# A change to a kernel

A Trainium2 kernel in Tile. Each change is traced through the code before it is run; then its result is given, and at the end why.

## The inputs

From the reference program:

~~~python
D_MODEL = 1024
BATCH = 1
SEQ = 1024
DEPTH = 1
CTX_LEN = 256
GRID_W = 64
N_MOD = 6
D_FF = 4 * D_MODEL
CHUNK = 64
NORM_EPS = 1e-6
HY_C = D_MODEL // 4
HY_ORDER = 2
HY_SHORT = 3
HY_EMB = 33
HY_FH = 64
HY_DECAY_TARGET = 1e-2
HY_FAST_PCT = 0.3
HY_SLOW_PCT = 1.5
GLA_H = 4
GLA_VW = 3 * D_MODEL // 8
GLA_KW = GLA_VW // 2
GLA_DK = GLA_KW // GLA_H
GLA_DV = GLA_VW // GLA_H
GLA_RANK = 16
GLA_TAU = 16.0
GDN_H = 4
GDN_W = 3 * D_MODEL // 8
GDN_D = GDN_W // GDN_H
GDN_SHORT = 7
D_MIX = HY_C + GLA_VW + GDN_W
HY_IN = 3 * HY_C
GLA_IN = 2 * GLA_KW + 2 * GLA_VW + 2 * GLA_RANK
GDN_IN = 4 * GDN_W + 4 * GDN_H
IN_SIZES = (HY_IN, GLA_IN, GDN_IN)
N_IN = HY_IN + GLA_IN + GDN_IN
kernel_name = 'hybrid_hyena_gla_gdn_prefix_dit'
F32 = jnp.float32
_drawn_inputs = setup_inputs
def setup_inputs(seed: int = 0) -> dict:
    key = jax.random.key(seed)
    ks = iter(jax.random.split(key, 32))
    nrm = lambda shape, std: std * jax.random.normal(next(ks), shape, F32)
    dt = jnp.exp(jax.random.uniform(next(ks), (DEPTH, 2, GDN_H), F32, math.log(1e-3), math.log(1e-1)))
    return {
        'x': nrm((BATCH, SEQ, D_MODEL), 1.0),
        'c': nrm((BATCH, D_MODEL), 1.0),
        'ctx': nrm((BATCH, CTX_LEN, D_MODEL), 1.0),
        'c_ctx': nrm((D_MODEL,), 1.0),
        'norm1_g': 1.0 + nrm((DEPTH, D_MODEL), 0.05),
        'norm2_g': 1.0 + nrm((DEPTH, D_MODEL), 0.05),
        'w_mod': nrm((DEPTH, D_MODEL, N_MOD * D_MODEL), D_MODEL ** -0.5),
        'b_mod': nrm((DEPTH, N_MOD * D_MODEL), 0.02),
        'w_in': nrm((DEPTH, D_MODEL, N_IN), D_MODEL ** -0.5),
        'w_out': nrm((DEPTH, D_MIX, D_MODEL), D_MIX ** -0.5),
        'hy_conv_w': nrm((DEPTH, HY_SHORT, HY_IN), HY_SHORT ** -0.5),
        'hy_conv_b': nrm((DEPTH, HY_IN), 0.02),
        'hy_f_w1': nrm((DEPTH, HY_EMB, HY_FH), HY_EMB ** -0.5),
        'hy_f_b1': nrm((DEPTH, HY_FH), 0.02),
        'hy_f_w2': nrm((DEPTH, HY_FH, HY_FH), HY_FH ** -0.5),
        'hy_f_b2': nrm((DEPTH, HY_FH), 0.02),
        'hy_f_w3': nrm((DEPTH, HY_FH, HY_ORDER * 2 * HY_C), 0.05 * HY_FH ** -0.5),
        'hy_sin_freq': 1.0 + nrm((DEPTH, 2, HY_FH), 0.05),
        'hy_d': nrm((DEPTH, HY_ORDER, HY_C), 1.0),
        'gla_w_a2': nrm((DEPTH, 2, GLA_RANK, GLA_KW), GLA_RANK ** -0.5),
        'gla_b_a': nrm((DEPTH, 2, GLA_KW), 0.02),
        'gla_norm_g': 1.0 + nrm((DEPTH, GLA_DV), 0.05),
        'gdn_conv_w': nrm((DEPTH, GDN_SHORT, 3 * GDN_W), GDN_SHORT ** -0.5),
        'gdn_a_log': jnp.log(jax.random.uniform(next(ks), (DEPTH, 2, GDN_H), F32, 1.0, 16.0)),
        'gdn_dt_bias': dt + jnp.log(-jnp.expm1(-dt)),
        'gdn_norm_g': 1.0 + nrm((DEPTH, GDN_D), 0.05),
        'w_mlp1': nrm((DEPTH, D_MODEL, D_FF), D_MODEL ** -0.5),
        'w_mlp2': nrm((DEPTH, D_FF, D_MODEL), D_FF ** -0.5),
        'final_norm_g': 1.0 + nrm((D_MODEL,), 0.05),
    }
def setup_inputs(seed=0):
    import zlib
    import numpy as np
    out = dict(_drawn_inputs(seed))
    spreads = {}
    factors = {'hy_conv_b': 2.95,
     'hy_sin_freq': 2.868,
     'gla_b_a': 8.0,
     'gla_norm_g': 5.043,
     'gdn_norm_g': 4.804,
     'hy_f_b2': 3.681}
    for name, (base, spread) in spreads.items():
        noise = np.random.default_rng([zlib.crc32(name.encode()), seed]).standard_normal(out[name].shape)
        drawn = base * np.exp(spread * noise) if base else spread * noise
        out[name] = __import__('jax').numpy.asarray(drawn.astype(out[name].dtype))
    for name, factor in factors.items():
        out[name] = (out[name] * factor).astype(out[name].dtype)
    return out
~~~

## The kernel

This version passes the check below. Parts that the changes do not touch are left out, as marked.

~~~python
import math
from contextlib import ExitStack, contextmanager
import numpy as np
import concourse.bass as bass
from concourse import mybir
F32 = mybir.dt.float32
F32R = mybir.dt.float32r
I32 = mybir.dt.int32
AF = mybir.ActivationFunctionType
ALU = mybir.AluOpType
PSUM = bass.MemoryType.PSUM
DRAM = bass.MemoryType.DRAM
ADD, SUB, MUL, MIN, MAX = ALU.add, ALU.subtract, ALU.mult, ALU.min, ALU.max
D = 1024
L = 1024
# ... lines 16 to 18 left out
_VC = {}
# ... lines 20 to 27 left out
PIX = {n: i for i, n in enumerate(PIECES)}
# ... lines 29 to 47 left out
def consts():
# ... lines 49 to 64 left out
    for nm, a in (("fw", fw), ("iv", iv)):
        a = a.reshape(128, 2, 4, 512)[:, :, list(CLASSES)]
# ... lines 67 to 74 left out
    c["gmask"] = np.ascontiguousarray(np.tile(np.concatenate([g[:32, :, :32], g[32:, :, 32:]]), (2, 1, 1))).astype(np.float32)
# ... lines 76 to 93 left out
def layout(x, c, ctx, c_ctx, norm1_g, norm2_g, w_mod, b_mod, w_in, w_out, hy_conv_w, hy_conv_b, hy_f_w1, hy_f_b1, hy_f_w2, hy_f_b2,
# ... lines 95 to 97 left out
    A = {}
    pk = lambda v, k: np.ascontiguousarray(v.reshape(k, 128).T)
    A["xT"] = np.ascontiguousarray(x[0].T.reshape(8, 128, L))
    A["ctxT"] = np.ascontiguousarray(ctx[0].T.reshape(8, 128, CTX).transpose(1, 0, 2))
    A["cc"] = np.ascontiguousarray(np.stack([c[0].reshape(8, 128).T, c_ctx.reshape(8, 128).T], axis=-1))
    A["wmod"] = np.ascontiguousarray(w_mod[0].reshape(8, 128, 3, 2, 1024).transpose(2, 0, 3, 1, 4))
    W = w_in[0].reshape(8, 128, -1)
    win = np.zeros((len(PIECES), 128, 8, 128), f)
    for i, segs in enumerate(piece_cols()):
        for o, s, n in segs:
            win[i, :, :, o:o + n] = W[:, :, s:s + n].transpose(1, 0, 2)
    A["win"] = win.reshape(len(PIECES), 128, 1024)
    blocks = lambda t, n: np.ascontiguousarray(t.reshape(n, 2, 4, 128, 2, 512).transpose(0, 3, 1, 4, 2, 5)).reshape(n, 128, 2, 2, 2048)
    A["wout"] = blocks(w_out[0].reshape(8, 128, 8, 128).transpose(2, 1, 0, 3), 1)
    A["w1"] = blocks(w_mlp1[0].reshape(8, 128, 32, 128).transpose(2, 1, 0, 3), 4)
    A["w2"] = blocks(w_mlp2[0].reshape(4, 8, 128, 8, 128).transpose(0, 3, 2, 1, 4), 4)
    v = np.zeros((128, NV), f)
    def put(n, a, rows=slice(None)):
# ... lines 116 to 125 left out
    for hh in range(2):
        put("glaba", ba[:, :, hh, :].transpose(2, 0, 1).reshape(48, 4), slice(64 * hh, 64 * hh + 48))
# ... lines 128 to 130 left out
    for d in range(2):
        put("alog", gdn_a_log[0, d][:, None], slice(64 + 32 * d, 68 + 32 * d))
        put("dtb", gdn_dt_bias[0, d][:, None], slice(64 + 32 * d, 68 + 32 * d))
    put("fvec", np.stack([hy_f_b1[0], hy_f_b2[0], hy_sin_freq[0, 0], hy_sin_freq[0, 1]], axis=-1), slice(0, 64))
# ... lines 135 to 139 left out
    A["vecs"] = v
    A["fw1"] = np.ascontiguousarray(hy_f_w1[0])
    A["fw2"] = np.ascontiguousarray(hy_f_w2[0])
    A["fw3"] = np.ascontiguousarray(hy_f_w3[0])
# ... lines 144 to 146 left out
    A["wa2"] = wa.reshape(48, 2, 128)
    return A
# ... lines 149 to 164 left out
PSG = 3
# ... lines 166 to 177 left out
class Build:
    def __init__(self, tc, I, out, dbg=None):
        self.tc, self.nc, self.I, self.out, self.dbg = tc, tc.nc, I, out, dbg or {}
    def show(self, name, ap):
        if name in self.dbg:
            o = self.dbg[name]
            assert tuple(o.shape) == tuple(ap.shape), (name, o.shape, ap.shape)
            self.nc.sync.dma_start(o, ap)
    def mm(self, out, lhsT, rhs, start=True, stop=True, more=False):
        return self.nc.tensor.matmul(out, lhsT=lhsT, rhs=rhs, start=start, stop=stop, skip_group_check=more)
    def mm3(self, out, a, b, start, stop, more=False):
        self.mm(out, a[0], b[0], start, False, more)
        self.mm(out, a[0], b[1], False, False, more)
        self.mm(out, a[1], b[0], False, stop, more)
    def eng(self, key, i=0):
        return {"v": self.nc.vector, "p": self.nc.gpsimd, "a": self.nc.scalar}[ENG[key][i]]
    def copy(self, key, i, out, a):
        e = self.eng(key, i)
        (e.copy if ENG[key][i] == "a" else e.tensor_copy)(out, a)
    def twice(self, key, i, out, a):
        if ENG[key][i] == "a":
            self.nc.scalar.mul(out, a, 2.0)
        else:
            self.tt(out, a, a, ADD, self.eng(key, i))
# ... lines 202 to 206 left out
    def tt(self, out, a, b, op, eng=None):
        return (eng or self.nc.vector).tensor_tensor(out, a, b, op)
# ... lines 209 to 211 left out
        return (eng or self.nc.vector).tensor_scalar(out, a, s1, s2, op0=op0, op1=op1)
    def stt(self, out, a, s, b, op0, op1, eng=None):
        return (eng or self.nc.vector).scalar_tensor_tensor(out, a, s, b, op0=op0, op1=op1)
    def act(self, out, a, f, bias=0.0, scale=1.0):
        if not isinstance(bias, float) or bias == 0.0:
            return self.nc.scalar.activation(out, a, f, bias=bias, scale=scale)
        return self.nc.scalar.activation(out, a, f, bias=self.cst(bias)[:a.shape[0], :], scale=scale)
# ... lines 219 to 229 left out
    def vec(self, n, i=None, rows=slice(None)):
        o, w = _VC[n]
        return self.vecs[rows, o:o + w] if i is None else self.vecs[rows, o + i:o + i + 1]
    def transpose(self, out, in_):
        p0, p1 = in_.base_partition(), in_.base_partition() + in_.shape[0]
        self.nc.tensor.transpose(out, in_, self.ident[p0:p1, p0:p1])
    def split(self, hi, lo, src, he=None, le=None):
        if he is None:
            self.nc.scalar.copy(hi, src)
# ... lines 239 to 244 left out
    def load_w(self, src):
        nc = self.nc
        st = self.W.tile([128, 1024], F32, name="ws", bufs=self.ws)
# ... lines 248 to 252 left out
    def run(self):
        tc, nc = self.tc, self.nc
        self._cst, self.y, self.nT, self.nS, self.rooms = {}, [], 0, 0, {i: i - 9 for i in range(4)}
        with ExitStack() as es:
# ... lines 257 to 262 left out
            self.ones = self.cp.tile([128, 128], F32, name="ones")
            nc.gpsimd.memset(self.ones, 1.0)
            self.A1 = self.cp.tile([128, 8], F32, name="A1")
            self.A1c = self.cp.tile([128, 8], F32, name="A1c")
            self.A2 = self.cp.tile([128, 8], F32, name="A2")
            self.dram()
            def tp(name, bufs, right=False, **k):
                p = tc.tile_pool(reuse_waits="tile", name=name, bufs=bufs, side="right" if right else "left", **k)
# ... lines 271 to 277 stand in the diff
            self.psb, self.pss, self.psd = psb[1], pss[1], psd[1]
            p0 = tp("p0", 1, True)
            self.p0 = p0[1]
            self.filter_load()
            self.mod_start()
            self.norm_load()
            nc.sync.dma_start(self.fw3, self.I["fw3"])
# ... lines 285 to 288 left out
            for _ in self.mod_group(0, self.psb, "psb", self.W, ("wl", "wh")):
# ... lines 290 to 299 left out
            for n_ in SEQ[0].split():
                piece(n_)
                for _ in range(MODN):
                    next(mods, None)
            for _ in mods:
                pass
            close(mw, h, psm, pss, lv)
# ... lines 307 to 316 left out
            self.inverse_start(ia[1])
            dw = tp("dw", 1, True)
            dec = self.gla_decays(dw[1])
            rest = [dec[int(n)] if n.isdigit() else (lambda n=n: (self.gate_piece if n[1] == "g" else piece)(n)) for n in SEQ[2].split()]
            self.rounds([self.inverse([X[2 * i + j]["NT"] for j in range(2)], (ia, ib)[i][1], psi[1], f"psi{i}") for i in range(2)], rest, EVERY)
            close(psi, dw, ib, ia)
            close(psb, cv, w, act)
# ... lines 324 to 333 stand in the diff
            close(g, lv, pss)
            hp, w, nl, psl, pss = tp("hp", 1), tp("W2", 1), tp("nl", 1, True), ps("psl", 4, True), ps("psg", PSG, True)
            self.pss = pss[1]
            self.HP, self.W, self.N, self.psl = hp[1], w[1], nl[1], psl[1]
            gates = self.load_gates([self.HP.tile([128, L], F32, name=f"h{i}") for i in range(GF, GF + 3)], "dg")
            self.load_y(range(5))
            self.gates = gates
            self.y += gates
            self.gdn_loops(X)
            close(nl, n, pss, psl)
# ... lines 344 to 370 left out
    def mod_group(self, g, psum, pname, wpool, wnames):
        nc = self.nc
        ps = psum.tile([128, 512], F32, name=pname)
        for kt in range(8):
            for hf in range(2):
                w = wpool.tile([128, 1024], F32, name=wnames[hf])
                nc.sync.dma_start(w, self.I["wmod"][g, kt, hf])
                for q2 in range(2):
                    q = 2 * hf + q2
                    self.mm(ps[32 * q:32 * q + 32, :], self.cs32[:, kt, :], w[:, 512 * q2:512 * q2 + 512], kt == 0, kt == 7)
            yield
        ms = wpool.tile([128, 1024], F32, name=wnames[0])[:, :512]
        nc.scalar.copy(ms, ps)
# ... lines 384 to 387 left out
        o, _ = _VC["bmod"]
# ... lines 389 to 392 left out
    def mod_rest(self, psum, pool):
        for g in (1, 2):
            yield from self.mod_group(g, psum, "psd", pool, ("mw", "mw"))
        self.stt(self.A2, self.modT[:, 32:40, 0], 1.0, self.vec("n2"), ADD, MUL)
# ... lines 397 to 407 left out
    def filter_features(self):
# ... lines 409 to 415 left out
        def layer(w, src, bi, fi):
            h = P.tile([64, 1024], F32, name="fh", bufs=2)
            for hf in range(2):
                ps = self.psd.tile([128, 512], F32, name="psd")[:64, :]
                self.mm(ps, w, src[:, 512 * hf:512 * hf + 512])
                a = P.tile([128, 512], F32, name="hd", bufs=2)[:64, :]
                k = P.tile([128, 512], F32, name="hd", bufs=2)[:64, :]
                self.ts(a, ps, self.vec("fvec", bi, slice(0, 64)), ADD, self.vec("fvec", fi, slice(0, 64)), MUL)
# ... lines 424 to 432 left out
    def filters(self):
# ... lines 434 to 437 left out
        for i, op in enumerate((ADD, SUB)):
            self.tt(w3[:, :, i, :], v3[:, :, 0, :], v3[:, :, 1, :], op)
        T = {}
        for ri, r in enumerate(CLASSES):
            fw = []
            for i, k in enumerate("hl"):
# ... lines 444 to 448 left out
            for o in range(2):
                S = []
                for mt in range(2):
                    ps = self.pss.tile([128, 512], F32, name="pss")
                    self.mm(ps, hv[:, r, 128 * mt:128 * mt + 128], w3[:, o].rearrange("p d c -> p (d c)"))
                    hd = P.tile([128, 2, 256], F32, name="hd", bufs=2)
                    self.tt(hd, ps.rearrange("p (a b) -> p a b", a=2), dec[:, mt:mt + 1, :].broadcast_to([128, 2, 256]), MUL)
                    if r == 0 and mt == 0:
                        ps = self.pss.tile([128, 512], F32, name="pss")[0:1, 0:256]
                        self.mm(ps, hv[:, 0, 0:1], v3[:, o, 0, :])
                        for i in range(2):
                            self.tt(hd[0:1, i, :], ps, dec[0:1, 0, :], MUL)
                    S.append([P.tile([128, 2, 256], F32R, name="S" + k, bufs=2) for k in "hl"])
                    self.split(S[mt][0], S[mt][1], hd, le=self.eng("Sl", 4 * ri + 2 * o + mt))
                def spectrum(cs, sd):
                    ps = self.pss.tile([128, 512], F32, name="pss")
                    for kt in range(2):
                        for mt in range(2):
                            self.mm3(ps[:, 256 * kt:256 * kt + 256], (fw[0][:, kt, mt, cs, :], fw[1][:, kt, mt, cs, :]), (S[mt][0][:, sd, :], S[mt][1][:, sd, :]),
# ... lines 468 to 470 left out
                for cs, sd in ((0, 0), (1, 1)) if r % 2 == 0 else ((0, 0), (1, 1), (1, 0), (0, 1)):
                    ps = spectrum(cs, sd)
                    if r < 2:
                        T[o, r, cs, sd] = new()
                        nc.scalar.copy(T[o, r, cs, sd], ps)
# ... lines 476 to 481 left out
        for o in range(2):
            t = lambda *k: T[(o,) + k]
            for g, k, a, b, op in ((0, 0, t(0, 0, 0), t(1, 0, 0), ADD), (0, 1, t(0, 1, 1), t(1, 1, 1), ADD),
                                   (2, 0, t(2, 0, 0), t(1, 1, 0), SUB), (2, 1, t(2, 1, 1), t(1, 0, 1), ADD)):
                f = P.tile([128, 512], F32, name=("hd", "ft")[k], bufs=2)
                u = 8 * o + 4 * (g > 0) + 2 * k
                self.tt(f, a, b, op, self.eng("ft", u))
                self.tt(a, a, b, SUB if op == ADD else ADD, self.eng("ft", u + 1))
# ... lines 490 to 496 stand in the diff
        self.x = [tile("alo7"), tile("alo6")] + [self.lvt()[:, :L] for _ in range(4)]
        self.x += [self.CH.tile([128, L], F32, name="ch") for _ in range(2)]
        for k in range(8):
            (nc.scalar if k % 2 else nc.sync).dma_start(self.x[k], self.I["xT"][k])
        self.cx = [t[:, :L].rearrange("p (a b) -> p a b", b=CTX) for t in self.room]
        for i in range(2):
            nc.scalar.dma_start(self.cx[i], self.I["ctxT"][:, 4 * i:4 * i + 4, :])
    def norm_stats(self):
# ... lines 505 to 509 left out
        for a, b in ((0, 512), (512, 1024), (1024, 1280)):
            ps = self.pss.tile([128, 512], F32, name="pss")[:, :b - a]
            for k in range(8):
# ... lines 513 to 516 left out
                self.mm(ps, self.ones, sq, k == 0, k == 7)
# ... lines 518 to 520 left out
            if b == L:
                for k, x in enumerate(self.x):
                    self.tt(x, x, rl, MUL, self.eng("xr", k))
        for x in self.cx:
            self.tt(x, x, rc.unsqueeze(1).broadcast_to([128, 4, CTX]), MUL)
    def norm_apply(self):
        self.stt(self.A1, self.modT[:, 8:16, 0], 1.0, self.vec("n1"), ADD, MUL)
        self.stt(self.A1c, self.modT[:, 8:16, 1], 1.0, self.vec("n1"), ADD, MUL)
        self.hh, self.hl, self.chh, self.chl = [], [], [], []
        for k in range(8):
            self.ts(self.x[k], self.x[k], self.A1[:, k:k + 1], MUL, self.modT[:, k, 0:1], ADD)
            self.parts(self.x[k], self.act_pool, f"ahi{k}", f"alo{k}", 1, self.hh, self.hl, ENG["pl"][k] == "p")
# ... lines 533 to 537 left out
    def parts(self, x, pool, hname, lname, bufs, his, los, pool_lo):
        sh = list(x.shape)
# ... lines 540 to 542 left out
    def proj(self, n, ctx=False):
        w = self.load_w(self.I["win"][PIX[n]])
        res = []
        for a, b in ((0, 512), (512, 1024)) + (((1024, 1280),) if ctx else ()):
            ps = self.psb.tile([128, 512], F32, name="psb")[:, :b - a]
            for k in range(8):
                if a < L:
                    r = (self.hh[k][:, a:b], self.hl[k][:, a:b])
                else:
                    r = (self.chh[k // 4][:, k % 4, :], self.chl[k // 4][:, k % 4, :])
                ks = slice(128 * k, 128 * k + 128)
# ... lines 554 to 560 left out
    def taps(self, res, taps, wname, i, bias):
# ... lines 562 to 564 left out
        for a, b, ps in res:
            self.act(acc[:, a:b], ps, AF.Identity, bias=bias if bias is not None else 0.0, scale=w(hw))
        for a, b, ps in res:
            av, zv = [x.rearrange("p (r c) -> p r c", c=64 if a < L else CTX) for x in (acc[:, a:b], ps)]
            n = av.shape[2]
# ... lines 570 to 596 left out
    def gla_piece(self, n):
# ... lines 598 to 601 left out
        with self.sooner(URGENT):
            for a, b, ps in res:
                if ctx:
                    nc.scalar.copy(t[:, a:b], ps)
                else:
                    nc.scalar.mul(t[:, a:b], ps, 48 ** -0.5)
# ... lines 608 to 614 left out
    def to_tokens(self, acc, nt):
        for t0 in range(0, nt, 4):
# ... lines 617 to 620 left out
            self.nc.scalar.copy(acc[:, 128 * t0:128 * (t0 + m)], ps)
    def gla_start(self, p, G):
        load = lambda n, sh, src: (lambda t: (self.nc.sync.dma_start(t, src), t)[1])(G.tile(sh, F32, name=n, bufs=2 if n == "qT" else 1))
        if p == 0:
            self.gmask = load("gmask", [128, 7, 32], self.I["gmask"])
        return dict(kT=load("kT", [128, LC], self.dz[f"gk{p}"]), qT=load("qT", [128, L], self.dz[f"gq{p}"]))
    def gla_decays(self, P):
# ... lines 628 to 636 left out
        def one(p, d):
            if not x:
                start()
            g, t = [self.CV.tile([128, LC], F32, name="acc", bufs=2) for _ in range(2)]
            ba = self.vec("glaba", 2 * d + p)
            for a, b in ((0, 512), (512, 1024), (1024, 1280)):
                ps = self.psb.tile([128, 512], F32, name="psb")[:, :b - a]
                self.mm(ps, wa2[32 * d:32 * d + 16, p, :], x["ab"][32 * d:32 * d + 16, a:b])
# ... lines 645 to 653 left out
    def gla_pair(self, p, mid, G):
        nc = self.nc
        x = self.gla_start(p, G)
        kT, qT = x["kT"], x["qT"]
        both = G.tile([128, 2 * LC], F32, name="cum")
        cum = [both[:, :LC], both[:, LC:]]
        for d in range(2):
            nc.sync.dma_start(cum[d], self.dcum[p][d])
        c64 = lambda t: t.rearrange("p (a b) -> p a b", b=64)
        bf, rb = cum
        tot = (c64(bf)[:, :, 63:64], c64(rb)[:, :, 0:1])
        yield
        AA = G.tile([128, 2, 2, 8, 32], F32, name="A")
# ... lines 667 to 683 stand in the diff
                    self.tt(v(ek)[:, :, 1, :], rm.broadcast_to([128, nb, s]), v(rb)[:, :, 1, :], SUB, self.eng("ekr", 7 * p + li))
                    self.act(ek[:, :L], ek[:, :L], AF.Exp, scale=1.0 / 16)
# ... lines 686 to 699 stand in the diff
                m = self.gmask[:, li:li + 1, :].bitcast(I32).broadcast_to([128, 16, 32])
                nc.vector.copy_predicated(A[1].rearrange("p h t i -> p (h t) i"), m, ps.rearrange("p h t i -> p (h t) i"))
        yield
        dec = G.tile([128, 2, 20], F32, name="dec")
        vt = G.tile([128, 10, 192], F32, name="vt")
        nc.sync.dma_start(vt, self.dvt[:, :, 192 * p:192 * p + 192])
        S = [G.tile([128, 16, 96], F32, name=f"S{d}") for d in range(2)]
        kts = []
        for d in range(2):
            self.act(dec[:, d, :], tot[d][:, :, 0], AF.Exp, scale=1.0 / 16)
            e = self.lvt()
            self.tt(c64(e), tot[d].broadcast_to([128, 20, 64]), c64(cum[d]), SUB, self.eng("te", 2 * p + d))
            self.act(e, e, AF.Exp, scale=1.0 / 16)
            self.tt(e, e, kT, MUL, self.eng("ke", 2 * p + d))
            kt = self.lvt([128, 10, 128])
            kts.append(kt)
            for t0, nt in ((0, 4), (4, 4), (8, 2)):
                pt = self.pss.tile([128, 512], F32, name="pss")
                for u in range(nt):
                    self.transpose(pt[:, 128 * u:128 * u + 128], e[:, 128 * (t0 + u):128 * (t0 + u) + 128])
                self.copy("kt", 2 * p + d, kt[:, t0:t0 + nt, :], pt[:, :128 * nt].rearrange("p (a b) -> p a b", b=128))
        order = [[16, 17, 18, 19] + list(range(15)), [19, 18, 17, 16] + list(range(15, 0, -1))]
        cur = [None, None]
        for s0 in (0, 10):
            for d in range(2):
                ch = order[d][s0:s0 + 10]
                ps = [self.pss.tile([128, 512], F32, name="pss") for _ in range(2)]
                for i, n in enumerate(ch):
                    r = slice(64 * (n % 2), 64 * (n % 2) + 64)
                    for hh in range(2):
                        self.mm(ps[n % 2][64 * hh:64 * hh + 64, 96 * (i // 2):96 * (i // 2) + 96], kts[d][r, n // 2, 64 * hh:64 * hh + 64],
                                vt[r, n // 2, 96 * hh:96 * hh + 96])
                for i, n in enumerate(ch):
                    if n == 19 and d == 0:
                        o = S[0][:, 0, :]
                    elif n == 16 and d == 1:
                        o = S[1][:, 15, :]
                    elif n < 16:
                        o = S[d][:, n + 1 if d == 0 else n - 1, :]
                    else:
                        o = G.tile([128, 96], F32, name="sc", bufs=2)
                    u = ps[n % 2][:, 96 * (i // 2):96 * (i // 2) + 96]
                    if cur[d] is None:
                        nc.vector.tensor_copy(o, u)
                    else:
                        self.stt(o, cur[d], dec[:, d, n:n + 1], u, MUL, ADD)
# ... lines 746 to 772 stand in the diff
        sq = self.lvt()
        ss = G.tile([128, 16], F32, name="ss")
        for t in range(0, 8, 4):
            self.act(sq[:, :768], og[:, t:t + 4, :].rearrange("p t e -> p (t e)"), AF.Square)
            nc.vector.tensor_reduce(ss[:, 2 * t:2 * t + 8], sq[:, :768].rearrange("p (t e) -> p t e", e=96), axis=mybir.AxisListType.X, op=ADD)
        self.act(ss, ss, AF.Sqrt, bias=EPS, scale=1.0 / 96)
        nc.vector.reciprocal(ss, ss)
        ov = og.rearrange("p t (h e) -> p (t h) e", h=2)
        self.tt(ov, ov, ss.unsqueeze(2).broadcast_to([128, 16, 96]), MUL, self.eng("ov", p))
        if p == 0:
            self.copy("mid", 0, mid, og[:, :, 128:])
        else:
            m = AA.rearrange("p o h t i -> p (o h t i)").rearrange("p (t e) -> p t e", t=8)
            self.copy("mid", 1, m[:, :, :64], mid)
            self.copy("mid", 2, m[:, :, 64:], og[:, :, :64])
        for i, src in ((0, og[:, :, :128]),) if p == 0 else ((1, m), (2, og[:, :, 64:])):
            gate = self.lvt()[:, :L]
            nc.sync.dma_start(gate, self.dz[f"gg{i}"])
            for hf in range(2):
                ps = self.pss.tile([128, 512], F32, name="pss")
                for u in range(4):
                    self.transpose(ps[:, 128 * u:128 * u + 128], src[:, 4 * hf + u, :])
                c = slice(512 * hf, 512 * hf + 512)
                self.stt(gate[:, c], ps, self.vec("glagn", i), gate[:, c], MUL, MUL)
            nc.sync.dma_start(self.dy[2 + i], gate)
    def gdn_rows(self, room):
        nc = self.nc
        hv = slice(64, 128)
# ... lines 801 to 820 left out
        for d, r in ((0, slice(64, 96)), (1, slice(96, 128))):
            last = c128(g)[r, :, 127:128] if d == 0 else c128(g)[r, :, 0:1]
            self.tt(c128(gl)[r], last.broadcast_to([32, 10, 128]), c128(g)[r], SUB)
        col = {}
        for i, (nm, src, off) in enumerate((("G", g, 0), ("GL", gl, 0), ("LB", sg, 4))):
            c = col[nm] = cols[:, 80 * i:80 * i + 80].rearrange("p (t d h) -> p t d h", t=10, d=2)
            for t0, nt in ((0, 8), (8, 2)):
# ... lines 828 to 830 left out
                for d in range(2):
                    nc.vector.tensor_copy(c[:, t0:t0 + nt, d, :], ps[:, :64 * nt].rearrange("p (t e) -> p t e", e=64)[:, :, 32 * d + off:32 * d + off + 4])
# ... lines 833 to 845 left out
    def gdn_start(self, P):
# ... lines 847 to 854 left out
        for i, n in enumerate(("nG", "kg", "sEG", "sNEG")):
            E[n] = E["cols"][:, i]
        return X
    def gdn_prep(self, hd, NT):
        nc, A, E = self.nc, self.TM, self.E
        bank = lambda: self.psp.tile([128, 512], F32, name="psp")
        hc = slice(96 * hd, 96 * hd + 96)
        k, q = A.tile([128, 10, 96], F32, name="k"), A.tile([128, 8, 96], F32, name="q")
        for n, t in (("k", k), ("q", q)):
            nc.scalar.dma_start(t, self.dtok[n][:, :, hc])
        ss, r = [A.tile([128, 18], F32, name=n) for n in ("ss", "rs")]
# ... lines 866 to 871 left out
        for t, o, nt, eng in ((k, 0, 10, self.eng("pk", hd)), (q, 10, 8, self.eng("pq", hd))):
            self.tt(t, t, r[:, o:o + nt].unsqueeze(2).broadcast_to([128, nt, 96]), MUL, eng)
        for d in range(2):
            kd = A.tile([128, 10, 96], F32, name="kd", bufs=2)
            self.tt(kd, k, E["kg"][:, :, d, hd:hd + 1].broadcast_to([128, 10, 96]), MUL, self.eng("kd", 2 * hd + d))
            nc.sync.dma_start(self.dkn[d][:, :, hc], kd)
        AT = []
        for d in range(2):
            dm = A.tile([128, 8, 128], F32, name="dm", bufs=3)
            db = NT[d]
            row = self.drow[32 * d + hd:32 * d + hd + 1, :]
            nc.scalar.dma_start(dm.rearrange("p t i -> p (t i)"), row[:, :L].broadcast_to([128, L]))
            nc.scalar.dma_start(db[:, 8:].rearrange("p t i -> p (t i)"), row[:, L:].broadcast_to([128, CTX]))
# ... lines 885 to 887 left out
            for x, t0, m in ((db[:, 8:], 8, 2), (dm, 0, 8)):
                self.tt(x, x, E["tri"][:, d:d + 1, :].broadcast_to([128, m, 128]), ADD, self.eng("tri", 4 * hd + 2 * d + (m == 8)))
# ... lines 890 to 892 left out
        for ta in range(0, 10, 2):
# ... lines 894 to 899 left out
            KQ = A.tile([96, 512], F32, name="KQ", bufs=2)[:, :2 * w]
            self.copy("KQ", 5 * hd + ta // 2, KQ, ps[:96, :2 * w])
            nc.sync.dma_start(self.dKQ[hd][:, 256 * ta:256 * ta + 2 * w], KQ)
            ps = bank()
            for tt in range(2):
                c = w * tt
                self.mm(ps[:, w * tt:w * tt + w], KQ[:, c:c + 128], KQ[:, c:c + w])
# ... lines 907 to 914 left out
    def inverse_start(self, P):
        nc, E = self.nc, self.E
        for n, shape, src, dt, eng in (("sel", [128, 16, 128], self.I["sel"], F32R, nc.gpsimd), ("eye", [128, 2, 16], self.I["eye16"], F32, nc.scalar)):
            E[n] = P.tile(shape, dt, name=n)
            eng.dma_start(E[n], src)
    def rounds(self, gens, fill=(), every=1):
        n, fill = 0, list(fill)
# ... lines 922 to 939 left out
        self.on = self.N.tile([128, 8, 384], F32, name="on")
# ... lines 941 to 957 left out
    def head_gate(self, o, tiles, P, gates, gn):
# ... lines 959 to 968 left out
        for i in range(2):
            ov = o[:, i, :].rearrange("p (h e) -> p h e", h=4)
            self.tt(ov, ov, ss[:, i, :].unsqueeze(2).broadcast_to([128, 4, 96]), MUL)
        yield
        a, b = tiles
        for i in range(3):
            ps = self.pss.tile([128, 512], F32, name="pss")[:, :256]
# ... lines 976 to 980 left out
    def gdn_head(self, hd, step, NT, ecol):
        nc, N, E = self.nc, self.N, self.E
        hc = slice(96 * hd, 96 * hd + 96)
        on = self.on[:, :, 96 * hd:96 * hd + 96]
        bank = lambda: self.psl.tile([128, 512], F32, name="psl")
        S = None
        for st in range(10):
# ... lines 988 to 994 left out
            if not first:
# ... lines 996 to 1002 left out
                for d in range(2):
                    for j in range(1 if ctx else 2):
                        self.mm(ps[:, 192 * d + 96 * j:192 * d + 96 * j + 96], kq[:, d, 128 * j:128 * j + 128], S[:, d, :])
# ... lines 1006 to 1015 left out
            for d in range(2):
                self.mm(ps[:, 96 * d:96 * d + 96], NT[d][:, ts[d], :], r[d])
# ... lines 1018 to 1020 left out
            self.copy("u", hd, vn, pv)
            yield
            if st < 9:
                S2 = N.tile([96, 2, 96], F32, name=f"S{hd}", bufs=2)
                if not first:
                    for d in range(2):
                        self.times("S2", 2 * hd + d, S2[:, d, :], S[:, d, :], ecol[:96, d, ts[d]:ts[d] + 1])
                pn = bank()
                for d in range(2):
                    self.mm(pn[:96, 96 * d:96 * d + 96], kv[:, 1, d, hc], vn[:, d, :])
# ... lines 1031 to 1036 left out
                S = S2
            yield
            if not ctx:
                pa = bank()
                for d in range(2):
                    self.mm(pa[:, 96 * d:96 * d + 96], at[:, d, :], vn[:, d, :])
# ... lines 1043 to 1051 left out
    def inverse(self, NTs, A, psi, pname):
        g = int(pname[-1])
        yield from self.inverse_(NTs, A, psi, pname, g)
    def inverse_(self, NTs, A, psi, pname, g):
# ... lines 1056 to 1058 left out
        tile = lambda nm, a, n=npb: A.tile([128, n, a], F32, name=nm)
        quad = q0, q1, q2, q3 = [slice(32 * i, 32 * i + 32) for i in range(4)]
        lo, hi = slice(0, 64), slice(64, 128)
        m0, m1 = self.vec("m0"), self.vec("m1")
        halves = ((0, slice(0, nf), 1), (1, slice(nf, npb), -1))
        bank = lambda n, e: psi.tile([128, 512], F32, name=pname)[:, :n * e].rearrange("p (n e) -> p n e", e=e)
        hs = lambda h: slice(nh * h, nh * h + nh)
        C = tile("i0", 32)
        for d, ds, _ in halves:
            for h in range(2):
                for qi, qd in enumerate(quad):
                    o, i = C[qd, ds, :][:, hs(h), :], NTs[h][d][qd, :, 32 * qi:32 * qi + 32]
                    self.copy("C", 8 * g + 4 * h + qi, o, i)
        off = tile("i1", 32, nf)
        self.ts(off[:, :, 16:32], C[:, :nf, 16:32], m0, MUL, eng=self.eng("off", 2 * g))
        self.ts(off[:, :, 0:16], C[:, nf:, 0:16], m1, MUL, eng=self.eng("off", 2 * g + 1))
        work = A.tile([128, 2, 2, 16, nf], F32, name="i2")
        Lc, Y = work[:, 0], work[:, 1]
        for d, ds, st in halves:
# ... lines 1078 to 1080 left out
        Lp = A.tile([128, 2, 2, 16, nf], F32R, name="i3")
        Lh, Ll = Lp[:, 0], Lp[:, 1]
        self.split(Lh, Ll, Lc)
        for d in range(2):
            self.copy("Y", 2 * g + d, Y[:, d], E["eye"][:, d, :].unsqueeze(2).broadcast_to([128, 16, nf]))
        for j in range(15):
# ... lines 1087 to 1091 left out
            for d in range(2):
                ps = pq[:, d] if both else psi.tile([128, 512], F32, name=pname)[:, :nf * m].rearrange("p (e n) -> p e n", e=m)
                s = E["sel"][:, j if d == 0 else 15 - j, :]
                self.mm(ps, s, Lh[:, d, j + 1:, :], d == 0 or not both, False)
                self.mm(ps, s, Ll[:, d, j + 1:, :], False, d == 1 or not both)
                if not both:
                    self.tt(t[:, d], ps, Y[:, d, j:j + 1, :].broadcast_to([128, m, nf]), MUL)
            yield
            if both:
                self.tt(t, pq, Y[:, :, j:j + 1, :].broadcast_to([128, 2, m, nf]), MUL)
# ... lines 1102 to 1112 left out
        self.copy("T32", 2 * g, T32[:, :nf, 0:16], mix[0][:, :, 0:16])
        self.copy("T32", 2 * g + 1, T32[:, nf:, 16:32], mix[0][:, :, 16:32])
        V = tile("i0", 32, nf)
        for a, w in ((0, 10), (10, 10)):
            ps = bank(w, 32)
            for n in range(w):
                for qd in quad:
                    self.mm(ps[qd, n, :], off[qd, a + n, :], Y16[qd, a + n, :])
            yield
            self.copy("V", 2 * g + a // 10, V[:, a:a + w, :], ps)
            yield
        for a, w in ((0, 10), (10, 10)):
            ps = bank(w, 32)
            for n in range(w):
                for qd in quad:
                    self.mm(ps[qd, n, :], V[qd, a + n, :], mix[1][qd, a + n, :])
            yield
            c = slice(a, a + w)
# ... lines 1131 to 1135 left out
        for h in range(2):
# ... lines 1137 to 1141 left out
            for t in range(nh):
                self.mm(ps[q1, t, :], F_[q0, t, 32:64], Y32[q0, of + t, :])
                self.mm(ps[q3, t, :], F_[q2, t, 96:128], Y32[q2, of + t, :])
                self.mm(ps[q0, t, :], B_[q1, t, 0:32], Y32[q1, ob + t, :])
                self.mm(ps[q2, t, :], B_[q3, t, 64:96], Y32[q3, ob + t, :])
            yield
            self.copy("V64", 2 * g + h, V64, ps)
            yield
            pu = bank(nh, 32)
            for t in range(nh):
                f, b = of + t, ob + t
                self.mm(pu[q0, t, :], V64[q1, t, :], T32[q1, f, :])
                self.mm(pu[q2, t, :], V64[q3, t, :], T32[q3, f, :])
                self.mm(pu[q1, t, :], V64[q0, t, :], T32[q0, b, :])
                self.mm(pu[q3, t, :], V64[q2, t, :], T32[q2, b, :])
            yield
            nc.vector.transpose(Yh[q1, :, 0:32], pu[q0])
            nc.vector.transpose(Yh[q2, :, 32:64], pu[q3])
            for n, (o, i) in enumerate(((F_[q0, :, 32:64], pu[q0]), (F_[q2, :, 96:128], pu[q2]), (B_[q1, :, 0:32], pu[q1]), (B_[q3, :, 64:96], pu[q3]))):
                self.copy("pu", 8 * g + 4 * h + n, o, i)
            for d, o in ((0, of), (1, ob)):
                for qi, qd in enumerate(quad):
                    self.copy("NT", 16 * g + 8 * h + 4 * d + qi, NTs[h][d][qd, :, 32 * qi:32 * qi + 32], T32[qd, o:o + nh, :])
            for qi, qd in enumerate(quad):
                o = of if qi < 2 else ob
                self.copy("Yh", 8 * g + 4 * h + qi, Yh[qd, :, 32 * (qi % 2):32 * (qi % 2) + 32], Y32[qd, o:o + nh, :])
            yield
        for h in range(2):
# ... lines 1170 to 1172 left out
            for a, m in ((0, 8), (8, 2)):
                ps = bank(m, 64)
                for n in range(m):
                    self.mm(ps[hi, n, :], F_[lo, a + n, 64:128], Yh[lo, a + n, :])
                    self.mm(ps[lo, n, :], B_[hi, a + n, 0:64], Yh[hi, a + n, :])
                yield
                self.copy("V128", 4 * g + 2 * h + (a > 0), V[:, a:a + m, :], ps)
                yield
            for a, m in ((0, 8), (8, 2)):
                ps = bank(m, 64)
                for n in range(m):
                    self.mm(ps[lo, n, :], V[hi, a + n, :], F_[hi, a + n, 64:128])
                    self.mm(ps[hi, n, :], V[lo, a + n, :], B_[lo, a + n, 0:64])
                yield
                nc.scalar.copy(F_[lo, a:a + m, 64:128], ps[lo])
                nc.vector.tensor_copy(B_[hi, a:a + m, 0:64], ps[hi])
    def load_y(self, which):
        for i in which:
            self.y.append(self.HP.tile([128, L], F32, name=f"h{i + 3 if i >= GF else i}"))
        for c in range(2):
            for i in which:
                if i < 4 or c == 0:
                    s = slice(512 * c, 512 * c + 512) if i < 4 else slice(0, L)
                    YQ(self.nc).dma_start(self.y[i][:, s], self.dy[i][:, s])
    def hyena(self):
# ... lines 1198 to 1202 left out
        for i in range(4):
            t = self.lvt()
# ... lines 1205 to 1209 left out
    def long_conv(self, o, y, B):
        nc, H = self.nc, self.H
        flat = lambda t: t.rearrange("p a b -> p (a b)")
        bank = lambda: self.pss.tile([128, 512], F32, name="pss")
# ... lines 1214 to 1227 left out
        for kt in range(2):
            for half in range(2):
                fw = table("fw", kt, half).rearrange("p j s (m c k) -> p j s m c k", m=2, c=2)
                for j in range(2):
# ... lines 1232 to 1237 left out
                    nc.scalar.copy(flat(B[kt][CLASSES[i]]), ps)
        for kt in range(2):
            W = self.spectra(o, kt, B[kt])
            for half in range(2):
                iv = table("iv", kt, half).rearrange("p j s (c m) -> p j s c m", c=2)
                for j in range(2):
# ... lines 1244 to 1247 left out
                    for ct in range(2):
                        cc = slice(128 * ct, 128 * ct + 128)
# ... lines 1250 to 1259 left out
        for ct in range(2):
            for hf in range(2):
                g = flat(B[0][2 * ct + hf])
                cols = slice(512 * hf, 512 * hf + 512)
                nc.sync.dma_start(g, self.dz[f"hy{2 + 2 * o + ct}"][:, cols])
                self.tt(y[ct][:, cols], y[ct][:, cols], g, MUL, self.eng("yg", 4 * o + 2 * ct + hf))
    def spectra(self, o, kt, b):
# ... lines 1267 to 1280 left out
        for g, (z, t) in enumerate(((b[3], b[5]), (b[0], b[1]), (b[6], b[2]), (b[4], b[5]))):
            both = lambda k: f[:, g, k:k + 1, :].broadcast_to([128, 2, 256])
# ... lines 1283 to 1304 left out
    def weights(self, src, order):
        gp = self.nc.gpsimd
        at, todo, tiles = {}, [list(t) for t in PLANS[order]], {}
# ... lines 1308 to 1328 left out
        def get(i, p):
            return self.operand(self.W, "S", 4, tiles[at[i]][:, 512 * p:512 * p + 512], gp)
        return get, begin, lambda i: further(at[i])
    def stage(self, src, order, moving, take, after=None, last=None, first=None):
# ... lines 1333 to 1350 left out
        for n, i in enumerate(order):
            begin_w(n + 2)
            if last and n == 6:
                s = [w(i, p) for p in range(4)]
                for j in range(2):
                    c = slice(256 * j, 256 * j + 256)
                    for p in range(4):
                        ps, _ = bank(i, p)
                        for k in range(4):
                            ks = slice(128 * k, 128 * k + 128)
# ... lines 1361 to 1422 left out
        def add(ps, m, c, s=slice(0, 512)):
# ... lines 1424 to 1437 left out
        def take(i, p, ps, s=slice(0, 512)):
# ... lines 1439 to 1462 left out
        ps = self.psb.tile([128, 512], F32, name="psb")
# ... lines 1464 to 1468 left out
        ps = self.psb.tile([128, 512], F32, name="psb")
# ... lines 1470 to 1554 left out
~~~

## The check

Each version is built for the chip and then run in the instruction-level simulator with its race detector on. The run must end, and the outputs must be finite and agree with the reference within bounds. A version can fail by a data race, a semaphore race, a deadlock, NaN or inf, wrong values, a read of memory that it has not written, or a refusal by the build. The simulator fills memory that was never written with NaN and refuses most reads of bytes that still belong to an earlier tile. Tile gives a tile its slot at its first write; tiles of one tag take their slots in the order in which the code first writes them, while other ready work may be reordered; a deadlock over slots is found when the kernel is built. The race detector takes semaphore waits and drains, with what follows from them, as order. Queue order serves between TensorE's matmuls and transposes, except in the row-tile case below; on another engine it does not order a compute instruction's write after an earlier compute instruction's read, whatever the distance. It also counts as data races, when nothing orders them, two engines on one PSUM bank and 32-partition quadrant, reads included; two matmuls from different row tiles of one tiling mode into one bank and quadrant; and two Pool instructions in which different Q7 cores both read or both write the same 16 partitions, the cores being counted from each operand's start partition. A wait on an engine's compute instruction covers its earlier compute instructions. Most reads of SBUF or PSUM bytes last written under another tensor's name are refused, padding included.

## Change 1, to the kernel above

~~~diff
--- before.py
+++ after.py
@@ -271,7 +271,7 @@
                 return p, p.__enter__()
             close = lambda *ps: [p[0].__exit__(None, None, None) for p in ps]
             ps = lambda name, bufs, right=False: tp(name, bufs, right, space=PSUM)
-            self.ws = 1
+            self.ws, self.lvs = 1, 4
             act, w, cv, ch, lv = tp("act", 1), tp("W", 2), tp("cv", 1), tp("ch", 2), tp("lv", 4, True)
             self.act_pool, self.W, self.CV, self.CH, self.LV = act[1], w[1], cv[1], ch[1], lv[1]
             psb, psd, pss, psm = ps("psb", 3), ps("psd", 1), ps("pss", 3, True), ps("psm", 1, True)
@@ -324,10 +324,7 @@
             lv, g, pss = tp("lv2", 4), tp("gla", 1), ps("pss2", 4)
             self.LV, self.pss = lv[1], pss[1]
             mid = g[1].tile([128, 8, 64], F32, name="mid")
-            self.bd = [g[1].tile([128, 16, 2, 64], F32, name=f"bd{i}") for i in range(2)]
-            for t in self.bd:
-                for hh in range(2):
-                    nc.gpsimd.memset(t[64 * hh:64 * hh + 64, :, 1 - hh, :], 0.0)
+            self.lvs = 7
             pairs = [self.gla_pair(p, mid, g[1]) for p in range(2)]
             for p in PAIRS:
                 next(pairs[p], None)
@@ -490,7 +487,7 @@
                 nc.sync.dma_start(self.dF[o][:, :, g, k, :], f.rearrange("p (a b) -> p a b", a=2))
                 nc.sync.dma_start(self.dF[o][:, :, g + 1, k, :], a.rearrange("p (a b) -> p a b", a=2))
     def lvt(self, shape=(128, LC), dt=F32):
-        return self.LV.tile(list(shape), dt, name="lv", bufs=4)
+        return self.LV.tile(list(shape), dt, name="lv", bufs=self.lvs)
     def norm_load(self):
         nc = self.nc
         tile = lambda n: self.act_pool.tile([128, L], F32, name=n)
@@ -667,17 +664,15 @@
         A = [AA[:, i] for i in range(2)]
         halves = [slice(64 * hh, 64 * hh + 64) for hh in range(2)]
         for li, s in enumerate((32, 16, 8, 4, 2, 1, 0)):
-            bd = self.bd[li % 2]
+            eq = self.lvt()
             if s:
-                eq = self.lvt()
                 v = lambda t: t[:, :L].rearrange("p (a h s) -> p a h s", h=2, s=s)
                 nb = L // (2 * s)
                 fm, rm = v(bf)[:, :, 0, s - 1:s], v(rb)[:, :, 1, 0:1]
                 self.tt(v(eq)[:, :, 0, :], v(rb)[:, :, 0, :], rm.broadcast_to([128, nb, s]), SUB, self.eng("eqf", 7 * p + li))
                 self.tt(v(eq)[:, :, 1, :], v(bf)[:, :, 1, :], fm.broadcast_to([128, nb, s]), SUB, self.eng("eqr", 7 * p + li))
                 self.act(eq[:, :L], eq[:, :L], AF.Exp, scale=1.0 / 16)
-                for hh, r in enumerate(halves):
-                    self.tt(bd[r, :, hh, :], c64(eq)[r, :16, :], c64(qT)[r, :, :], MUL, self.eng(f"qh{hh}", 7 * p + li))
+                self.tt(eq[:, :L], eq[:, :L], qT, MUL, self.eng("qh0", 7 * p + li))
                 if s > 1:
                     ek = self.lvt()
                     self.tt(v(ek)[:, :, 0, :], fm.broadcast_to([128, nb, s]), v(bf)[:, :, 0, :], SUB, self.eng("ekf", 7 * p + li))
@@ -686,14 +681,14 @@
                     self.tt(ek[:, :L], ek[:, :L], kT[:, :L], MUL, self.eng("kk", 7 * p + li))
                 keys = ek if s > 1 else kT
             else:
-                for hh, r in enumerate(halves):
-                    self.twice(f"qd{hh}", p, bd[r, :, hh, :], c64(qT)[r, :, :])
+                nc.scalar.mul(eq[:, :L], qT, 2.0)
             ps = self.pss.tile([128, 512], F32, name="pss").rearrange("p (h t i) -> p h t i", h=2, i=32)
             for n in range(16):
                 for b in range(2):
-                    c = 32 * (b if li else 1 - b)
+                    c = 64 * n + 32 * (b if li else 1 - b)
                     r = 64 * (n % 2) + 32 * b
-                    self.mm(ps[r:r + 32, :, n // 2, :], keys[:, 64 * n + 32 * b:64 * n + 32 * b + 32], bd[:, n, :, c:c + 32])
+                    for hh, hr in enumerate(halves):
+                        self.mm(ps[r:r + 32, hh, n // 2, :], keys[hr, 64 * n + 32 * b:64 * n + 32 * b + 32], eq[hr, c:c + 32])
             if li < 2:
                 self.copy("A", 2 * p + li, A[li], ps)
             else:
@@ -746,27 +741,22 @@
                     cur[d] = o
         yield
         ps = [self.pss.tile([128, 512], F32, name="pss")[:, :384].rearrange("p (t e) -> p t e", e=192) for _ in range(4)]
-        A2 = self.bd[0].rearrange("p (t h) c i -> p t h c i", h=2)
-        for par in range(2):
-            for b in range(2):
-                r = slice(64 * par + 32 * b, 64 * par + 32 * b + 32)
-                for off in range(2):
-                    c = 32 * (1 - b if off else b)
-                    self.copy("A2", 8 * p + 4 * par + 2 * b + off, A2[r, :, :, par, c:c + 32], A[1 - off][r].rearrange("p h t i -> p t h i"))
+        quad = [slice(32 * i, 32 * i + 32) for i in range(4)]
         for t in range(8):
             for hh in range(2):
-                self.mm(ps[t // 2][:, t % 2, 96 * hh:96 * hh + 96], A2[:, t, hh].rearrange("p c i -> p (c i)"), vt[:, t, 96 * hh:96 * hh + 96],
-                        hh == 0 and t % 2 == 0, False)
+                for off in range(2):
+                    for i, r in enumerate(quad):
+                        self.mm(ps[t // 2][quad[i ^ off], t % 2, 96 * hh:96 * hh + 96], A[1 - off][r, hh, t, :], vt[r, t, 96 * hh:96 * hh + 96],
+                                hh == 0 and t % 2 == 0 and off == 0, False)
         for d in range(2):
-            e, q2 = self.lvt(), self.bd[1 - d]
+            e = self.lvt()
             self.act(e[:, :L], cum[d][:, :L], AF.Exp, scale=1.0 / 16)
-            for hh, r in enumerate(halves):
-                self.tt(q2[r, :, hh, :], c64(e)[r, :16, :], c64(qT)[r, :, :], MUL, self.eng("q2", 4 * p + 2 * d + hh))
+            self.tt(e[:, :L], e[:, :L], qT, MUL, self.eng("q2", 4 * p + 2 * d))
             for t in range(8):
-                for hh in range(2):
+                for hh, hr in enumerate(halves):
                     for par, r in enumerate(halves):
                         n = 2 * t + par
-                        self.mm(ps[t // 2][r, t % 2, 96 * hh:96 * hh + 96], q2[:, n, hh, :], S[d][:, n, :], False, d == 1 and hh == 1 and t % 2 == 1)
+                        self.mm(ps[t // 2][r, t % 2, 96 * hh:96 * hh + 96], e[hr, 64 * n:64 * n + 64], S[d][hr, n, :], False, d == 1 and hh == 1 and t % 2 == 1)
         og = vt[:, :8]
         for i in range(4):
             self.copy("og", 4 * p + i, og[:, 2 * i:2 * i + 2, :], ps[i])
~~~

### Trace

1. The diff, hunk by hunk.
- Hunk 1: sets `self.lvs = 4` before the first `lv` pool.
- Hunk 2: removes the two `bd` tiles [128,16,2,64] and their four GpSimd memsets; sets `self.lvs = 7` for pool `lv2`.
- Hunk 3: `lvt` takes `bufs=self.lvs`.
- Hunk 4: `eq` is allocated at every level and multiplied by `qT` in place over all 128 partitions.
- Hunk 5: at s=0, `eq = 2*qT` on ScalarE. The score matmul splits into two K=64 matmuls, on rows 0-63 and 64-127, into one `pss` tile.
- Hunk 6: the `A2` copies go. `A·vt` becomes K=32, M=32 matmuls into four `pss` tiles. The `q2` matmuls become K=64, M=64 on `e[hr]`, `S[d][hr]`.

2. Slots and space. In the first pool `lvs` is 4, equal to the old constant. In `lv2` three more slots cost 3 × 1280 × 4 B = 15360 B per partition. The two `bd` tiles freed 2 × 16·2·64·4 B = 16384 B. The GLA phase shrinks by 1024 B.

Can the `lv` tag run out? A level holds `eq` and `ek`. At s=1 and s=0, `keys` is `kT`, so one tile is enough. The state phase of a pair holds two `kt` tiles and one `e`. Even with both pairs interleaved, the tag now has 7 slots where it had 4, and the one added allocation, `eq` at s=0, is released after that level's matmuls. No slot cycle arises.

3. Who writes `eq` before its reads? For s>0 the two `SUB` lines fill halves h=0 and h=1 of `[:, :L]`. `Exp` and the `MUL` by `qT` follow in place. At li=6, `nc.scalar.mul(eq[:, :L], qT, 2.0)` writes all of `[:, :L]`. The reads use c = 64n + 32·(b or 1−b), at most 64·15+32 = 992, ending at 1024 = L. Columns 1024 to 1279 are never read. The removed memsets only ordered the zero blocks before the K=128 matmuls, and nothing reads those blocks now.

4. Values of the score matmul. The old form contracted 128 rows of `keys` against `bd[:, n, hh, c:c+32]`, which is nonzero only on rows `halves[hh]`. The new form contracts exactly those rows, `keys[hr]` against `eq[hr, 64n+c]`. The sum is the same.

`lhsT` and `rhs` both start at partition 0 or 64. The output starts at r ∈ {0,32,64,96}. The Trainium skill, "TensorE: Matmul & The Clock Gate", takes the row tile from the operands' start partition and the column tile from the output's, at multiples of 32. These operands are legal.

5. Banks of the score matmul. `ps` is one [128,512] fp32 tile, which is 2 KiB per partition and one bank. Head hh occupies columns 256hh to 256hh+255. The line is `self.mm(ps[r:r + 32, hh, n // 2, :], keys[hr, ...], eq[hr, c:c + 32])`, with hh as the innermost loop. At li=0:
- n=0, b=0, r=0. hh=0: rows 0-63, out partitions 0-31, columns 0-31. hh=1: rows 64-127, out partitions 0-31, columns 256-287.
- n=0, b=1, r=32: the same pair on quadrant 1.
- n=7, b=0, r=64: columns 96-127 and 352-383, quadrant 2, rows 0 and 64.
- n=15, b=1, r=96: columns 224-255 and 480-511, quadrant 3, rows 0 and 64.

Each trip therefore issues two adjacent matmuls of one tiling mode (64 rows × 32 columns). They come from row tiles 0 and 64 and write one bank and one quadrant. In the old code every matmul here had K=128, a single row tile.

6. Does anything order each pair? MATMULs start and finish in program order, but matmuls on distinct row groups run concurrently. The Trainium skill, "PSUM — Partial Sum Buffer", states that different row tiles may not access one bank at the same time and that software must synchronise them. It also warns that disjoint columns do not help, because the unit is bank × quadrant.

Tile gives two TensorE instructions queue order only, and the check does not accept queue order across row tiles. Is there a wait between hh=0 and hh=1? Both read `ek` and `eq`. Each was last written by one instruction over all 128 partitions (`kk`, `qh0`), so the hh=0 matmul already waits for both. The hh=1 matmul has nothing new to wait on, and neither input depends on the hh=0 matmul. No printed line adds a dependency or a drain, and both heads share one PSUM tile. The pair is unordered on every schedule, and the detector counts it as a data race. It first appears at li=0, n=0, b=0 of the first pair run.

7. Start flags at the score stage. Every matmul has start and stop true, so each overwrites its own columns. Clearing the bits leaves data untouched, and nothing accumulates. The `A` copy sees all 128 × 512 elements written: n%2 and b cover four quadrants, n//2 and hh cover the columns.

8. The `A·vt` matmuls, `ps[t // 2][quad[i ^ off], ...]` with operands on `quad[i]`. For t=0, hh=0:
- off=0 runs four diagonal tiles, row i to quadrant i, with start true. This clears the bank's bits on each quadrant once.
- off=1 runs row 0 to quadrant 1, row 1 to 0, row 2 to 3, row 3 to 2, accumulating on columns 0-95.

For hh=1 and odd t, off=0 finds clear bits and overwrites, and off=1 adds. The old `A2` placed `A[1-off]` of row block (par,b) at column 64par + 32(b xor off), which equals `quad[i ^ off]`. The values agree. But quadrant 0 of the bank is written from row tile 0 and then from row tile 32 five instructions later, in the same 32×32 mode and with no wait. This is the same conflict a second time.

9. The `q2` matmuls. `e[hr, 64n:64n+64]` against `S[d][hr, n, :]` reproduces the zero-padded product, with n up to 15 and columns up to 1024. `e[:, :L]` is written by `Exp` and `MUL` first. For t=0, par=0, partitions 0-63 of bank `ps[0]` receive hh=0 from rows 0-63 (columns 0-95). They then receive hh=1 from rows 64-127 (columns 96-191) two instructions later. This is a third unordered pair, in 64×64 mode.

10. Possible refusal by the group check. `mm` has a group check behind `skip_group_check`, and step 8 now opens the group with four quadrant starts. The check's rules are not printed, and the Trainium skill does not say. A full set of starts still precedes all accumulation in each bank, so no printed line points to a refusal.

11. Weighing. Space, slots, initialisation and arithmetic close in steps 2 to 4 and 7. The row-tile conflict of step 6 is certain on every schedule and comes first in GLA. Steps 8 and 9 repeat it later. A refusal is possible but unsupported by the printed lines. The forecast is a data race on the `pss` bank at the first score matmuls.

Verdict before the run: it fails with a data race (chance of passing: 4 in 100).

### Result

The version failed with a data race.

~~~text
PsumBankConflict: PSUM bank conflict (core 0): PE WRITE(pss_6307) and the earlier PE WRITE(pss_6307) both use PSUM bank 0, partitions 0-31, and nothing orders them: the earlier instruction is PE instruction #3656 and engine PE is only synchronized with PE instructions through #3654. PSUM collision: two Tensor Engine matmuls from different row tiles (stationary operands at SBUF partitions 0 and 64, tiling mode 64x32) write the same PSUM bank quadrant (partitions 0-31 and 0-31) without ordering. The PE array runs different row tiles of one tiling mode concurrently; on trn2 this is NRT error 1004 (PSUM_COLLISION) at 4 or more fp32 columns per matmul and silently wrong sums at 1-2 columns.
Prior Instruction I-6308 :  PE Matmult wait:S[DVE_49]>=807 out=[dt.float32@pss_6307_set:[[512, 32], [1, 32]]] in=[dt.float32@lv_6297_set+32:[[1280, 64], [1, 32]], dt.float32@lv_6302_set:[[1280, 64], [1, 32]]] start_tensor_calc=True stop_tensor_calc=True tile_size=(64, 32) tile_position=(0, 0) 
Current Instruction I-6309 :  PE Matmult out=[dt.float32@pss_6307_set+256:[[512, 32], [1, 32]]] in=[dt.float32@lv_6297_set+81952:[[1280, 64], [1, 32]], dt.float32@lv_6302_set+81920:[[1280, 64], [1, 32]]] start_tensor_calc=True stop_tensor_calc=True tile_size=(64, 32) tile_position=(64, 0) 
~~~

## Trying a fix

Steps 5 and 6 found this fault: PE instruction #3656 and I-6309 are the two head matmuls, stationary at partitions 0 and 64, in mode 64x32, both writing pss_6307. Steps 8 and 9 name two more. Each PSUM bank quadrant needs one row tile, or a wait or an explicit drain between different row tiles of one tiling mode.

~~~diff
--- before.py
+++ after.py
@@ -683,5 +683,5 @@
             else:
                 nc.scalar.mul(eq[:, :L], qT, 2.0)
-            ps = self.pss.tile([128, 512], F32, name="pss").rearrange("p (h t i) -> p h t i", h=2, i=32)
+            ps = [self.pss.tile([128, 512], F32, name="pss")[:, :256].rearrange("p (t i) -> p t i", i=32) for _ in range(2)]
             for n in range(16):
                 for b in range(2):
@@ -689,10 +689,12 @@
                     r = 64 * (n % 2) + 32 * b
                     for hh, hr in enumerate(halves):
-                        self.mm(ps[r:r + 32, hh, n // 2, :], keys[hr, 64 * n + 32 * b:64 * n + 32 * b + 32], eq[hr, c:c + 32])
+                        self.mm(ps[hh][r:r + 32, n // 2, :], keys[hr, 64 * n + 32 * b:64 * n + 32 * b + 32], eq[hr, c:c + 32])
             if li < 2:
-                self.copy("A", 2 * p + li, A[li], ps)
+                for hh in range(2):
+                    self.copy("A", 2 * p + li, A[li][:, hh], ps[hh])
             else:
-                m = self.gmask[:, li:li + 1, :].bitcast(I32).broadcast_to([128, 16, 32])
-                nc.vector.copy_predicated(A[1].rearrange("p h t i -> p (h t) i"), m, ps.rearrange("p h t i -> p (h t) i"))
+                m = self.gmask[:, li:li + 1, :].bitcast(I32).broadcast_to([128, 8, 32])
+                for hh in range(2):
+                    nc.vector.copy_predicated(A[1][:, hh], m, ps[hh])
         yield
         dec = G.tile([128, 2, 20], F32, name="dec")
@@ -741,12 +743,17 @@
                     cur[d] = o
         yield
-        ps = [self.pss.tile([128, 512], F32, name="pss")[:, :384].rearrange("p (t e) -> p t e", e=192) for _ in range(4)]
         quad = [slice(32 * i, 32 * i + 32) for i in range(4)]
-        for t in range(8):
-            for hh in range(2):
-                for off in range(2):
-                    for i, r in enumerate(quad):
-                        self.mm(ps[t // 2][quad[i ^ off], t % 2, 96 * hh:96 * hh + 96], A[1 - off][r, hh, t, :], vt[r, t, 96 * hh:96 * hh + 96],
-                                hh == 0 and t % 2 == 0 and off == 0, False)
+        og = vt[:, :8]
+        for i in range(4):
+            ps = [self.pss.tile([128, 512], F32, name="pss")[:, :384].rearrange("p (t e) -> p t e", e=192) for _ in range(2)]
+            for t in (2 * i, 2 * i + 1):
+                for hh in range(2):
+                    for off in range(2):
+                        for j, r in enumerate(quad):
+                            self.mm(ps[off][quad[j ^ off], t % 2, 96 * hh:96 * hh + 96], A[1 - off][r, hh, t, :], vt[r, t, 96 * hh:96 * hh + 96])
+            o = og[:, 2 * i:2 * i + 2, :]
+            self.copy("og", 4 * p + i, o, ps[0])
+            self.tt(o, o, ps[1], ADD)
+        ps = [[self.pss.tile([128, 512], F32, name="pss")[:, :384].rearrange("p (t e) -> p t e", e=96) for _ in range(2)] for _ in range(2)]
         for d in range(2):
             e = self.lvt()
@@ -757,8 +764,9 @@
                     for par, r in enumerate(halves):
                         n = 2 * t + par
-                        self.mm(ps[t // 2][r, t % 2, 96 * hh:96 * hh + 96], e[hr, 64 * n:64 * n + 64], S[d][hr, n, :], False, d == 1 and hh == 1 and t % 2 == 1)
-        og = vt[:, :8]
-        for i in range(4):
-            self.copy("og", 4 * p + i, og[:, 2 * i:2 * i + 2, :], ps[i])
+                        self.mm(ps[hh][t // 4][r, t % 4, :], e[hr, 64 * n:64 * n + 64], S[d][hr, n, :], d == 0 and t % 4 == 0, d == 1 and t % 4 == 3)
+        for hh in range(2):
+            for i in range(2):
+                o = og[:, 4 * i:4 * i + 4, 96 * hh:96 * hh + 96]
+                self.tt(o, o, ps[hh][i], ADD)
         sq = self.lvt()
         ss = G.tile([128, 16], F32, name="ss")
~~~

Scores use one tile per head, A·vt one per off, and the state products one per head and four t, so every bank quadrant sees a single row tile. At most four pss tiles are live, matching pss2. VectorE adds the parts into og, which overwrites only vt columns already read. The risks are a later fault that the race hid, the reordering of a start flag, and the added live tiles. Chance of passing: 80 in 100.

The patched version passed the check.

The pass bears out the cause and shows that four `pss2` slots and the moved start flags hold in the simulator; the patched version was not run on a chip. The patch cures the fault and keeps the change. It gives up summing all the parts in PSUM, where only the two directions' state products are still summed, and adds eight VectorE adds per pair. With two score tiles per level, the four `pss` slots hold the scores of two levels instead of four. The mends for steps 8 and 9 were not tested alone.

## Why change 1 failed

The rule comes from the Trainium skill, "PSUM — Partial Sum Buffer": different row tiles of one tiling mode must not write one bank and quadrant unordered, and error 1004 was measured from 4 fp32 columns up. These matmuls write 32, so a chip would be harmed too (not run). In the original kernel the zero-padded `bd` kept K=128, a single row tile.

The trace in hindsight. Steps 5 and 6 decided it, and they hold: the trip, the row tiles, the mode and the missing wait are as the message shows.

Step 2 took `LC` as 1280 from left-out lines, and the message's stride confirms it. Its slot argument also rested on the unprinted `PAIRS`, and step 10 on an unprinted group check. The failing version was built and simulated, which settles the slot doubt. The conflicts of steps 8 and 9 were never reached (not run). They are likely races of the same kind, and the patched version rewrites both places.

To carry over. When a change splits a K=128 matmul into matmuls on partition slices, list each one's operand start partition with its output bank and quadrant. Different row tiles of one tiling mode that share a bank and quadrant need separate PSUM tiles, or a wait or an explicit drain, even on disjoint columns.
